# A change to a kernel

A Trainium2 kernel in raw Bass. Each change is traced through the code before it is run; then its result is given, and at the end why.

## The inputs

From the reference program:

~~~python
D_MODEL = 1024
BATCH = 1
SEQ = 256
DEPTH = 2
GRID_W = 64
CTX_LEN = 256
HEAD_DIM = 64
MIX_HEADS = D_MODEL // HEAD_DIM
A_Q_HEADS = MIX_HEADS // 2
A_KV_HEADS = A_Q_HEADS // 4
B_Q_HEADS = MIX_HEADS - A_Q_HEADS
B_KV_HEADS = B_Q_HEADS // 4
WINDOW = 128
BLOCK = 128
NA_ROWS = 8
NA_COLS = 16
NA_QCOLS = 16
NA_KCOLS = NA_QCOLS + NA_COLS
C_HEADS = D_MODEL // (2 * HEAD_DIM)
C_V_DIM = 2 * HEAD_DIM
D_FF = 4 * D_MODEL
ROPE_THETA = 10000.0
EPS = 1e-6
A_QW = A_Q_HEADS * HEAD_DIM
A_KVW = A_KV_HEADS * HEAD_DIM
B_QW = B_Q_HEADS * HEAD_DIM
B_KVW = B_KV_HEADS * HEAD_DIM
EVEN_WIDTHS = (A_QW, A_KVW, A_KVW, B_QW, B_KVW, B_KVW)
EVEN_IN = A_QW + 2 * A_KVW + B_QW + 2 * B_KVW
EVEN_OUT = A_QW + B_QW
C_QKW = C_HEADS * 2 * HEAD_DIM
C_VW = C_HEADS * C_V_DIM
ODD_IN = 2 * C_QKW + C_VW
A_HEADS = 6
A_NOPE = 64
A_ROPE = 32
A_V = 64
Q_LORA = 768
KV_LORA = 256
B_HEADS = 6
DILATED_PATTERNS = ((128, 1), (512, 4), (2048, 16))
C_HEADS_2 = 4
IDX_HEADS = 8
IDX_DIM = 64
def setup_inputs(seed=0):
    out = dict(first_inputs(seed))
    for name, value in second_inputs(seed + 1).items():
        if name != "x":
            out[name + "_2"] = value
    return out
def setup_inputs(seed=0):
    import zlib
    import numpy as np
    out = dict(_drawn_inputs(seed))
    spreads = {}
    factors = {'norm1_g': 5.11,
     'a_sink': 8.0,
     'b_rpb': 8.0,
     'lam_q1': 8.0,
     'lam_k1': 3.142,
     'lam_q2': 3.138,
     'subln_g': 6.192,
     'b_ada_2': 5.642,
     'q_norm_g_2': 8.0,
     'kv_norm_g_2': 8.0}
    for name, (base, spread) in spreads.items():
        noise = np.random.default_rng([zlib.crc32(name.encode()), seed]).standard_normal(out[name].shape)
        drawn = base * np.exp(spread * noise) if base else spread * noise
        out[name] = jnp.asarray(drawn.astype(out[name].dtype))
    for name, factor in factors.items():
        out[name] = (out[name] * factor).astype(out[name].dtype)
    return out
~~~

## The kernel

This version passes the check below. Parts that the changes do not touch are left out, as marked.

~~~python
import math
from contextlib import ExitStack
import concourse.bass as bass
import numpy as np
from concourse import mybir
F32 = mybir.dt.float32
F32R = mybir.dt.float32r
ALU = mybir.AluOpType
ACT = mybir.ActivationFunctionType
AX = mybir.AxisListType
P = 128
D = 1024
KT = D // P
N = 256
# ... lines 15 to 17 left out
ADA_N = 384
GROUP = 4 * ADA_N
QUARTERS = 4
# ... lines 21 to 25 left out
C_ID, C_ONE, C_RQ, C_RM = 0, 128, 256, 384
C_COS, C_SIN, C_COSM, C_SINM = 512, 768, 1024, 1280
C_WIN, C_NBR, C_CAU = 1536, 2048, 2560
# ... lines 29 to 34 left out
U_L0_OUT = L0_FM + 2
U_L0_MLP = U_L0_OUT + KT
MLP_UNITS = QUARTERS * 16
U_L1 = U_L0_MLP + MLP_UNITS
L1_FM = 16
U_L1_OUT = U_L1 + L1_FM + 8
U_L1_MLP = U_L1_OUT + KT
U_B2 = U_L1_MLP + MLP_UNITS
# ... lines 43 to 47 left out
def program(nc, wall, aall, const, prm, xin, rpb, ali, out):
    with ExitStack() as top:
# ... lines 50 to 52 left out
        def sem(name):
            if name not in sems:
                sems[name] = top.enter_context(nc.semaphore(name))
            return sems[name]
        ps = top.enter_context(nc.psum_tensor("ps", [P, 8, 512], F32))
        X = sb("X", [P, KT, 2 * N])
# ... lines 59 to 63 left out
        RS = sb("RS", [P, 512])
# ... lines 65 to 74 left out
        ones = cst[:, C_ONE:C_ONE + P]
        E = wk1[:, :, :].rearrange("p (g r) n -> p g r n", g=2)
        PT = wk2[:, :, :].rearrange("p (g r) n -> p g r n", g=2)
        SQ = wk1
        Y = wk2[:, 0:2, :]
        DG = RS[:, :].rearrange("p (g r n) -> p g r n", g=2, r=2)
        OS = RS[:, 0:N].rearrange("p (g n) -> p g n", g=2)
        DS = RS[:, N:2 * N].rearrange("p (g n) -> p g n", g=2)
# ... lines 83 to 93 left out
        s0 = ExitStack()
        Q0 = sb("Q0", [P, 8, 2 * N], F32, s0)
        K0 = sb("K0", [P, 2, 2, 2 * N], F32, s0)
        V0 = sb("V0", [P, 4, N], F32, s0)
        BI = sb("BI", [P, 2, 8, N], F32, s0)
        s0.close()
# ... lines 100 to 102 left out
        V1 = sb("V1", [P, 4, D], F32, s1)
# ... lines 104 to 115 left out
        GT = sb("GT", [P, KT, N], F32, b2)
# ... lines 117 to 122 left out
        MO = sb("MO", [P, 2, P], F32, b2)
        WI = sb("WI", [P, 2, 8], F32, b2)
        IX = sb("IX", [P, 384], F32, b2)
        M8 = sb("M8", [P, 16], F32, b2)
        PQ = sb("PQ", [P, 8, N], F32, b2)
        CQh = sb("CQh", [P, 8, N], F32R, b2)
        CQl = sb("CQl", [P, 8, N], F32R, b2)
# ... lines 130 to 141 stand in the diff
            return X[:, k, 0:T]
        def mod(scale_row, s, v, t0):
            return lambda k: SC[:, scale_row, k:k + 1], lambda k: adacol(s, v, t0 + k)
# ... lines 145 to 179 stand in the diff
            def __init__(self, T, rope, dst, rest=()):
                self.T, self.rope = T, rope
                self.dst = dst if isinstance(dst, list) else [(slice(0, dst.shape[0]), dst)]
                self.rest = rest
        class Proj:
            outs = 0
            ropes = 0
            def __init__(self, u0, tiles):
                self.u0, self.tiles = u0, tiles
                self.o0, self.r0 = Proj.outs, Proj.ropes
                Proj.outs += len(tiles)
                Proj.ropes += sum(t.rope is not None for t in tiles)
            def rope_index(self, i):
                return self.r0 + sum(t.rope is not None for t in self.tiles[:i])
# ... lines 194 to 218 left out
        p_a, p_b, V_B2, p_g, p_uq, p_uk, V_UV = [], [], [], [], [], [], []
        for l in range(2):
            u = U_B2 + l * B2_UNITS
            p_a.append(Proj(u, [Tile(256, None, PQ[:, i, :]) for i in range(8)] + [Tile(256, "m", KK[0:96, :])]))
# ... lines 223 to 234 left out
        class Job:
            def __init__(self, q, k, nk, bias, pre, post, v, dst, sink=None, diff=False, gate=None):
                self.q, self.k, self.nk, self.bias, self.pre, self.post = q, k, nk, bias, pre, post
                self.v, self.dst, self.sink, self.diff, self.gate = v, dst, sink, diff, gate
# ... lines 239 to 241 left out
        for kind in range(2):
            for i in range(4):
                for t in range(4):
# ... lines 245 to 251 left out
                    jobs.append(Job(
# ... lines 253 to 256 left out
                        dst=(Hh[:, 4 * kind + i, P * t:P * t + P], Hl[:, 4 * kind + i, P * t:P * t + P]),
                        sink=(2 * i if kind == 0 else None)))
        J_L0 = (0, len(jobs))
        for h in range(8):
            for t in range(2):
                jobs.append(Job(
# ... lines 263 to 265 left out
                    dst=(Hh[:, h, P * t:P * t + P], Hl[:, h, P * t:P * t + P]), diff=True))
        J_L1 = (J_L0[1], len(jobs))
        J_B2 = []
        for l in range(2):
            j0 = len(jobs)
            for i in range(3):
                for t in range(2):
                    jobs.append(Job(
# ... lines 274 to 278 left out
                        dst=(Gh[:, i, P * t:P * t + P], Gl[:, i, P * t:P * t + P]), gate=GT[:, i, P * t:P * t + P]))
            for i in range(3):
                for t in range(2):
                    jobs.append(Job(
# ... lines 283 to 286 left out
                        dst=(Gh[:, 3 + i, P * t:P * t + P], Gl[:, 3 + i, P * t:P * t + P]),
                        gate=GT[:, 3 + i, P * t:P * t + P]))
            for i in range(2):
                for t in range(2):
                    jobs.append(Job(
# ... lines 292 to 295 left out
                        dst=(Gh[:, 6 + i, P * t:P * t + P], Gl[:, 6 + i, P * t:P * t + P]),
                        gate=GT[:, 6 + i, P * t:P * t + P]))
            J_B2.append((j0, len(jobs)))
        GJOB = {g: n for n, g in enumerate(g for g in range(len(jobs)) if jobs[g].gate is not None)}
        HL = {}
        for g in range(len(jobs)):
# ... lines 302 to 308 stand in the diff
                if not isinstance(u, int) or u >= SLOTS:
                    sp.wait_ge(sem("w_lo"), u - (SLOTS - 1))
                src = wall[u] if isinstance(u, int) else wall[bass.ds(u, 1), :, :].rearrange("a p n -> p (a n)")
                sp.dma_start(raw[:, slot, :], src).then_inc(sem(f"w_landed{slot}"), 16)
            def ada_unit(a, slot):
                if not isinstance(a, int) or a >= ADA_SLOTS:
                    sp.wait_ge(sem("a_used"), a - (ADA_SLOTS - 1))
                src = aall[a] if isinstance(a, int) else aall[bass.ds(a, 1), :, :].rearrange("a p n -> p (a n)")
                sp.dma_start(aring[:, slot, :], src).then_inc(sem(f"a_landed{slot}"), 16)
            def mlp_loads(u0, a0):
                with sp.Fori(0, QUARTERS) as it:
                    for j in range(16):
                        weight(16 * it + (u0 + j), (u0 + j) % SLOTS)
                        if j % 2:
                            ada_unit(8 * it + (a0 + j // 2), (a0 + j // 2) % ADA_SLOTS)
# ... lines 324 to 327 left out
            sp.dma_start(X[:, :, :], xin).then_inc(sem("x_landed"), 16)
# ... lines 329 to 335 left out
            for u in range(SLOTS, U_L0_MLP):
# ... lines 337 to 341 left out
            mlp_loads(U_L0_MLP, 4 * KT)
            for u in range(U_L1, U_L1_MLP):
                weight(u, u % SLOTS)
            mlp_loads(U_L1_MLP, 8 * KT)
            for u in range(U_B2, UNITS):
                weight(u, u % SLOTS)
                if u == U_B2 + 8:
                    sp.wait_ge(sem("mlp_added"), 65)
# ... lines 350 to 353 left out
            sp.wait_ge(sem("modded"), norms["ln1"].t0 + 8)
            sp.dma_start(out, X[:, :, 0:N]).then_inc(sem("stored"), 16)
            sp.wait_ge(sem("stored"), 16)
        @block.scalar
        def _(act):
# ... lines 359 to 363 left out
            def ahead(u):
                if u + AHEAD < UNITS:
                    v = u + AHEAD
                    split_hi(v, v % SLOTS, v // SLOTS + 1)
            def ada_rows(g):
                act.wait_ge(sem("a_used"), 8 * g + 8)
# ... lines 370 to 383 stand in the diff
                    for c0, _, shift in n.streams:
                        c1 = min(c0 + N, n.T)
                        o, m = n.dst[0](k)[:, c0:c1], M[:, (n.t0 + k) % 2, c0:c1]
                        if n.keep or shift is None:
                            ins = act.activation(o, m, ACT.Copy)
# ... lines 389 to 391 left out
            def evac(pr, i):
                t, o = pr.tiles[i], pr.o0 + i
                act.wait_ge(sem("w_used"), pr.u0 + i + 1)
                bank = ps[:, o % 4, :]
                if t.rope is None:
                    for p, dst in t.dst:
                        ins = act.activation(dst, bank[p, 0:t.T], ACT.Copy)
                    ins.then_inc(sem("proj_out"), 1)
# ... lines 400 to 402 left out
                if r >= 2:
                    act.wait_ge(sem("rope_out"), r - 1)
                ins = act.activation(wk1[0:n, r % 2, 0:N], bank[0:n, 0:N], ACT.Copy)
                for p, dst in t.rest:
                    ins = act.activation(dst, bank[p, N:2 * N], ACT.Copy)
                ins.then_inc(sem("proj_out"), 1)
            def evac_v(u, o0, dsts):
                act.wait_ge(sem("w_used"), u + 1)
                for t, dst in enumerate(dsts):
                    act.activation(dst, ps[:, (o0 + t) % 4, 0:dst.shape[1]], ACT.Copy).then_inc(sem("proj_out"), 1)
            def attend(j0, j1):
                for s in range(j0, j1 + (6 if jobs[j0].diff else 4)):
                    if j0 <= s - 6 < j1 and jobs[s - 6].diff:
                        g = s - 6
                        act.wait_ge(sem("sub_tr"), g - j0 + 1)
                        act.activation(jobs[g].dst[0], ps[:, 5, 0:P], ACT.Identity, scale=SC[:, 12, 0:1])\
# ... lines 419 to 426 left out
                    if j0 <= s - 4 < j1:
                        g = s - 4
                        j = jobs[g]
                        if j.diff:
# ... lines 431 to 437 left out
                            act.activation(DS[:, g % 2, :], OS[:, g % 2, :], ACT.Square, accum_out=st[:, 11:12])\
                               .then_inc(sem("sub_sq"), 1)
                        elif j.gate is None:
                            act.wait_ge(sem("pv_done"), g + 1)
                            act.activation(j.dst[0], ps[:, 6 + g % 2, 0:P], ACT.Copy).then_inc(sem("o_hi"), 1)
                        else:
                            act.wait_ge(sem("o_m"), GJOB[g] + 1)
                            act.activation(j.dst[0], MO[:, g % 2, :], ACT.Copy).then_inc(sem("o_hi"), 1)
                    if s < j1:
# ... lines 447 to 450 left out
                        st = small[:, s % 4, :]
                        if j.sink is not None:
                            act.activation(st[:, 8:10], st[:, 8:10], ACT.Exp)
                        for r in range(2):
                            ins = act.activation(E[:, s % 2, r, 0:j.nk], ps[:, 2 * (s % 2) + r, 0:j.nk], ACT.Exp,
# ... lines 456 to 463 stand in the diff
                        if j < 8:
                            act.wait_ge(sem("w_used"), 16 * it + (u0 + j + 1))
                            act.wait_ge(sem("hid"), 8 * it + (h0 + j + 1))
# ... lines 467 to 473 stand in the diff
            for v in range(AHEAD):
                split_hi(v, v, 1)
            act.wait_ge(sem("lam_sum"), 1)
            act.activation(lam[:, 2:4], ps[:, 5, 0:2], ACT.Exp).then_inc(sem("lam_e"), 1)
            squares(norms["l0a"])
            for g in range(2):
                ada_rows(g)
            his(norms["l0a"])
            for i in range(L0_FM):
                ahead(U_L0 + i)
                evac(p_l0, i)
                if i == 5:
                    ada_rows(2)
            for h in range(2):
                ahead(U_L0 + L0_FM + h)
# ... lines 489 to 500 stand in the diff
                evac(p_l1, i)
            for c in range(4):
                u = U_L1 + L1_FM + 2 * c
                ahead(u)
# ... lines 505 to 516 stand in the diff
                for i in range(B2_FM1):
                    ahead(u0 + i)
                    evac(p_a[l], i)
                act.wait_ge(sem("rope_out"), p_a[l].r0 + 1)
                if l == 0:
# ... lines 522 to 525 left out
                squares(norms[f"q{l}"])
                squares(norms[f"kv{l}"])
                for i in range(4):
                    ahead(u0 + 9 + i)
                    evac(p_b[l], i)
                his(norms[f"q{l}"])
                for i in range(4, 7):
                    ahead(u0 + 9 + i)
                    evac(p_b[l], i)
                his(norms[f"kv{l}"])
                for i in range(7, B2_FM2):
                    ahead(u0 + 9 + i)
                    evac(p_b[l], i)
                for c in range(3):
                    u = u0 + 23 + 2 * c
                    ahead(u)
                    ahead(u + 1)
                    evac_v(u + 1, V_B2[l] + 2 * c + (8 if c else 0), [V2[:, t, N * c:N * c + N] for t in range(2)])
                    if c == 0:
                        act.wait_ge(sem("nlo"), norms[f"kv{l}"].h0 + 2)
                        for h in range(8):
                            act.wait_ge(sem("ix_ps"), 8 * l + h + 1)
                            act.activation(RI(h), ps[:, (O_IX[l] + h) % 4, 0:384], ACT.Relu, scale=0.125)\
                               .then_inc(sem("proj_out"), 1)
                for i in range(KT):
                    u = u0 + 29 + i
                    ahead(u)
                    act.wait_ge(sem("w_used"), u + 1)
                    bank = ps[:, (p_g[l].o0 + i) % 4, 0:N]
                    act.activation(PQ[:, i, :], bank, ACT.Tanh, scale=0.5)
                    act.activation(GT[:, i, :], bank, ACT.Copy, scale=0.5).then_inc(sem("proj_out"), 1)
                act.wait_ge(sem("ix_used"), 4 * (l + 1))
                for i in range(6):
                    ahead(u0 + 37 + i)
                    evac(p_uq[l], i)
                ahead(u0 + 43)
                act.wait_ge(sem("w_used"), u0 + 44)
                for i in range(3):
                    bank = ps[:, (p_uk[l] + i) % 4, 0:N]
                    act.activation(KA[0:64, 2 * i, :], bank[0:64, :], ACT.Copy)
                    act.activation(KA[0:64, 2 * i + 1, :], bank[64:128, :], ACT.Copy).then_inc(sem("proj_out"), 1)
                ahead(u0 + 44)
# ... lines 568 to 570 left out
                for i in range(KT):
                    ahead(u0 + 45 + i)
                squares(norms[f"ln{l}"])
# ... lines 574 to 576 left out
        def _(dve):
# ... lines 578 to 586 left out
            def ahead(u):
                if u + AHEAD < UNITS:
                    split_lo(u + AHEAD, (u + AHEAD) % SLOTS)
            def ada_cols(g, s, gl, vecs):
                dve.wait_ge(sem("ada_tr"), g + 1)
                src = ps[:, 7, 0:ADA_N].rearrange("p (c j r) -> p r j c", c=3, j=4)
                for v in vecs:
                    if isinstance(gl, int):
                        dst = ada[:, s, v, 12 * gl:12 * gl + 12]
                        bias = par[:, P_AB + 48 * s + 12 * gl:P_AB + 48 * s + 12 * gl + 12]
                    else:
                        dst = ada[:, s, v, bass.ds(12 * gl, 12)]
                        bias = par[:, bass.ds(12 * gl + (P_AB + 48 * s), 12)]
                    ins = dve.tensor_tensor(dst.rearrange("p (j c) -> p j c", j=4), src[:, v, :, :],
                                            bias.rearrange("p (j c) -> p j c", j=4), ALU.add)
                ins.then_inc(sem("ada_ready"), 1)
            def scale_row(row, s, v, t0, gain):
                src = ada[:, s, v, t0:t0 + 8]
                if gain is None:
                    link(dve.tensor_scalar(SC[:, row, :], src, 1.0, None, ALU.add))
# ... lines 607 to 613 stand in the diff
                dve.tensor_scalar(VR[:, 0, 0:n.T // P], VR[:, 0, 0:n.T // P], 1.0 / n.width, n.eps, ALU.mult, ALU.add)\
                   .then_inc(sem("var"), 1)
            def diagonals(n):
                dve.wait_ge(sem("rstd"), n.idx + 1)
                for t in range(n.T // P):
                    ins = dve.tensor_scalar(RS[:, P * t:P * t + P], ident, VR[:, 1, t:t + 1], None, ALU.mult)
                ins.then_inc(sem("diag"), 1)
            def modulate(n):
                root = ps[:, 7, :]
                def lo(k):
                    dve.wait_ge(sem("nhi"), n.h0 + k + 1)
                    m = M[:, (n.t0 + k) % 2, :]
                    for c0, _, shift in n.streams:
                        c1 = min(c0 + N, n.T)
                        h, o = n.dst[0](k)[:, c0:c1].bitcast(F32), n.dst[1](k)[:, c0:c1]
                        if n.keep or shift is None:
                            ins = dve.tensor_tensor(o, m[:, c0:c1], h, ALU.subtract)
                        else:
                            ins = dve.scalar_tensor_tensor(o, m[:, c0:c1], shift(k), h, ALU.add, ALU.subtract)
                    ins.then_inc(sem("nlo"), 1)
                dve.wait_ge(sem("spread"), n.idx + 1)
                for k in range(n.n):
                    t = n.t0 + k
                    if n.dst and n.h0 + k > 1:
                        dve.wait_ge(sem("nlo"), n.h0 + max(k - 1, 0))
                    src = n.src(k, n.T)
                    if n.keep:
                        x, g, b = n.keep[0](k), n.keep[1](k), n.keep[2]
                        ins = dve.scalar_tensor_tensor(x, src, g, root[:, 0:n.T], ALU.mult, ALU.mult)
                        if b is not None:
                            link(ins)
                            ins = dve.tensor_scalar(x, x, b(k), None, ALU.add)
                        if n.streams:
                            link(ins)
                            ins = dve.tensor_scalar(M[:, t % 2, 0:n.T], x, n.streams[0][1](k), n.streams[0][2](k),
                                                    ALU.mult, ALU.add)
                    else:
                        for c0, scale, _ in n.streams:
                            c1 = min(c0 + N, n.T)
                            ins = dve.scalar_tensor_tensor(M[:, t % 2, c0:c1], src[:, c0:c1], scale(k), root[:, c0:c1],
                                                           ALU.mult, ALU.mult)
                    ins.then_inc(sem("modded"), 1)
                    if n.dst and k:
                        lo(k - 1)
                if n.dst:
                    lo(n.n - 1)
            def rope(pr, i):
                t = pr.tiles[i]
# ... lines 662 to 664 left out
                if r >= 2:
                    dve.wait_ge(sem("rope_out"), r - 1)
                link(dve.tensor_tensor(wk1[0:n, 2 + r % 2, 0:N], wk1[0:n, r % 2, 0:N], cst[0:n, c:c + N], ALU.mult))
                link(dve.tensor_tensor(wk1[0:n, r % 2, 0:N], ps[0:n, 4 + r % 2, 0:N], cst[0:n, s:s + N], ALU.mult))
                for p, dst in t.dst:
                    ins = dve.tensor_tensor(dst, wk1[p, 2 + r % 2, 0:N], wk1[p, r % 2, 0:N], ALU.add)
                ins.then_inc(sem("rope_out"), 1)
            def steps(pr, lo, hi):
                for i in range(lo, hi):
                    ahead(pr.u0 + i)
                    if i and pr.tiles[i - 1].rope:
                        rope(pr, i - 1)
                if hi == len(pr.tiles) and pr.tiles[-1].rope:
                    rope(pr, hi - 1)
            def attend(j0, j1):
                for s in range(j0, j1 + (6 if jobs[j0].diff else 5)):
                    if j0 <= s - 6 < j1 and jobs[s - 6].diff:
                        g = s - 6
                        dve.wait_ge(sem("sub_hi"), g - j0 + 1)
                        dve.scalar_tensor_tensor(jobs[g].dst[1], ps[:, 5, 0:P], SC[:, 12, 0:1],
                                                 jobs[g].dst[0].bitcast(F32), ALU.mult, ALU.subtract)\
                           .then_inc(sem("sub_lo"), 1)
                    if j0 <= s - 5 < j1:
                        g = s - 5
                        j = jobs[g]
                        if not j.diff:
                            dve.wait_ge(sem("o_hi"), HL[g])
                            src = MO[:, g % 2, :] if j.gate is not None else ps[:, 6 + g % 2, 0:P]
                            dve.tensor_tensor(j.dst[1], src, j.dst[0].bitcast(F32), ALU.subtract)\
# ... lines 694 to 701 left out
                    if s < j1:
# ... lines 703 to 706 left out
                        if j.bias is not None:
                            nb = j.bias.shape[2]
                            w = ps[:, b0:b0 + 2, 0:nb]
                            if j.pre == 1.0:
                                link(dve.tensor_tensor(w, w, j.bias, ALU.add))
                            else:
                                link(dve.scalar_tensor_tensor(w, w, j.pre, j.bias, ALU.mult, ALU.add))
                        link(dve.tensor_reduce(st[:, 0:2], ps[:, b0:b0 + 2, 0:j.nk], AX.X, ALU.max))
# ... lines 715 to 722 left out
                    if j0 <= s - 1 < j1:
# ... lines 724 to 727 left out
                        if j.sink is not None:
                            link(dve.tensor_tensor(st[:, 4:6], st[:, 4:6], st[:, 8:10], ALU.add))
# ... lines 730 to 747 left out
            def index_heads(l, p):
                if p == 0:
                    dve.wait_ge(sem("proj_out"), O_IX[l])
                    link(dve.tensor_scalar(WI[:, :, :], V2[:, :, P:P + 8], 8 ** -0.5, None, ALU.mult))
                for h in (2 * p, 2 * p + 1):
                    dve.wait_ge(sem("proj_out"), O_IX[l] + h + 1)
                    for t in range(2):
                        sl = slice(KOFF[t], KOFF[t] + KLEN[t])
                        base = IX[:, sl] if h else cst[:, C_CAU + KOFF[t]:C_CAU + KOFF[t] + KLEN[t]]
# ... lines 757 to 772 left out
            def add_out(u0, o0, add):
                for i in range(KT):
                    ahead(u0 + i)
                    dve.wait_ge(sem("w_used"), u0 + i + 1)
                    add(i, ps[:, i % 4, :]).then_inc(sem("out_added"), 1)
            def gated(s, t0, T):
                def add(i, bank):
# ... lines 780 to 785 left out
            def mlp(u0, h0, T, s, g0, s_next, vecs):
                with dve.Fori(0, QUARTERS) as it:
                    def lo(j):
                        dve.wait_ge(sem("hid_h"), 8 * it + (h0 + j + 1))
                        dve.tensor_tensor(HIDl[:, j, 0:T], M[:, j % 2, 0:T], HIDh[:, j, 0:T].bitcast(F32),
                                          ALU.subtract).then_inc(sem("hid"), 1)
                    for j in range(16):
                        v = u0 + j + AHEAD
                        split_lo(16 * it + v, v % SLOTS)
                        if j < 8:
                            dve.wait_ge(sem("hid_r"), 8 * it + (h0 + j + 1))
                            dve.wait_ge(sem("hid"), 8 * it + (h0 + j + 1))
                            dve.tensor_tensor(M[:, j % 2, 0:T], Y[:, j % 2, 0:T], Y[:, j % 2, 0:T], ALU.mult)\
                               .then_inc(sem("hid_a"), 1)
                            dve.wait_ge(sem("hid_a"), 8 * it + (h0 + j + 1))
                            lo(j)
                        else:
                            i = j - 8
                            dve.wait_ge(sem("w_used"), 16 * it + (u0 + j + 1))
                            gated(s, 40, T)(i, ps[:, 2 + i % 2, :]).then_inc(sem("mlp_added"), 1)
                    ada_cols(1 * it + g0, s_next, it, vecs)
# ... lines 807 to 811 left out
            dve.memset(lam[:, 7:8], 0.0).then_inc(sem("mlp_added"), 1)
            dve.wait_ge(sem("silu_e"), 1)
            link(dve.tensor_scalar(stp[:, 1, :, :], stp[:, 0, :, :], 1.0, None, ALU.add))
# ... lines 815 to 825 left out
            link(dve.tensor_scalar(lam[:, 4:5], lam[:, 4:5], -LAM_INIT, None, ALU.add))
            variance(norms["l0a"])
            diagonals(norms["l0a"])
# ... lines 829 to 833 left out
            modulate(norms["l0a"])
# ... lines 835 to 837 left out
            for h in range(2):
                ahead(U_L0 + L0_FM + h)
# ... lines 840 to 843 left out
            add_out(U_L0_OUT, 0, gated(0, 16, 512))
            scale_row(2, 0, 0, 32, P_N2)
            scale_row(3, 0, 1, 32, P_N2)
            variance(norms["l0b"])
            diagonals(norms["l0b"])
            modulate(norms["l0b"])
            mlp(U_L0_MLP, 0, 512, 0, 4, 1, (0, 1))
# ... lines 851 to 854 left out
            variance(norms["l1a"])
            diagonals(norms["l1a"])
            modulate(norms["l1a"])
            steps(p_l1, 0, L1_FM)
            for v in range(8):
                ahead(U_L1 + L1_FM + v)
            attend(*J_L1)
            add_out(U_L1_OUT, 8, gated(1, 16, 256))
            variance(norms["l1b"])
            diagonals(norms["l1b"])
            modulate(norms["l1b"])
            mlp(U_L1_MLP, 32, 256, 1, 8, 2, (2,))
# ... lines 867 to 871 left out
            variance(norms["fin"])
            diagonals(norms["fin"])
            modulate(norms["fin"])
            for l in range(2):
                u0 = U_B2 + l * B2_UNITS
                steps(p_a[l], 0, B2_FM1)
# ... lines 878 to 888 left out
                for v in range(6):
                    ahead(u0 + 23 + v)
                    if v >= 2:
                        index_heads(l, v - 2)
                for i in range(KT):
                    ahead(u0 + 29 + i)
                    dve.wait_ge(sem("proj_out"), p_g[l].o0 + i + 1)
                    dve.scalar_tensor_tensor(GT[:, i, :], PQ[:, i, :], 1.0, GT[:, i, :], ALU.add, ALU.mult)
                    topk_round(l, i)
                steps(p_uq[l], 0, 6)
                ahead(u0 + 43)
                ahead(u0 + 44)
# ... lines 901 to 904 left out
                def add(i, bank, l=l):
                    x = X[:, i, 0:N]
                    link(dve.tensor_scalar(x, x, ALPHA, None, ALU.mult))
                    return dve.scalar_tensor_tensor(x, bank[:, 0:N], SC[:, 10 + l, i:i + 1], x, ALU.mult, ALU.add)
                add_out(u0 + 45, 16 + 8 * l, add)
                dve.wait_ge(sem("mean_sum"), l + 1)
                link(dve.tensor_scalar(RS[:, 0:N], ps[:, 7, 0:N], 1.0 / D, None, ALU.mult))
                for k in range(KT):
                    dve.tensor_tensor(X[:, k, 0:N], X[:, k, 0:N], RS[:, 0:N], ALU.subtract)\
                       .then_inc(sem("centred"), 1)
                variance(norms[f"ln{l}"])
                diagonals(norms[f"ln{l}"])
                modulate(norms[f"ln{l}"])
        @block.gpsimd
        def _(pool):
# ... lines 920 to 925 stand in the diff
                for g in range(j0, j1):
                    st = small[:, g % 4, :]
                    pool.wait_ge(sem("sub_sq"), g - j0 + 1)
                    pool.tensor_scalar(st[:, 12:13], st[:, 11:12], 1.0 / P, 1e-6, ALU.mult, ALU.add)\
                        .then_inc(sem("sub_var"), 1)
# ... lines 931 to 943 left out
            roots(norms["l0a"])
# ... lines 945 to 949 left out
            for t in range(2):
                ins = pool.tensor_tensor(BI[:, t, :, :], BI[:, t, :, :],
                                         cst[:, None, C_NBR + N * t:C_NBR + N * t + N].to_broadcast([P, 8, N]), ALU.add)
            ins.then_inc(sem("rpb_done"), 1)
            roots(norms["l0b"])
            roots(norms["l1a"])
            pool.wait_ge(sem("nlo"), norms["l1a"].h0 + 8)
# ... lines 957 to 959 left out
            roots(norms["l1b"])
            roots(norms["fin"])
            pool.wait_ge(sem("nlo"), norms["fin"].h0 + 8)
            zeros([lambda r: QZ[:, :, r, :], lambda r: KI[:, r, :]], "b2_zeros")
            pool.wait_ge(sem("b2_zeros"), 1)
            for l in range(2):
                pool.wait_ge(sem("rope_out"), p_a[l].r0 + 1)
                pool.tensor_copy(KA[64:96, :, :], KK[64:96, None, :].to_broadcast([32, 6, N])).then_inc(sem("kr_done"), 1)
                pool.wait_ge(sem("kr_done"), l + 1)
                roots(norms[f"q{l}"])
                roots(norms[f"kv{l}"])
                pool.wait_ge(sem("sel_done"), l + 1)
# ... lines 972 to 977 stand in the diff
            def mm3(o, a, b, first, last):
                pe.matmul(o, a[0], b[0], start=first, stop=False)
                pe.matmul(o, a[0], b[1], start=False, stop=False)
                return pe.matmul(o, a[1], b[0], start=False, stop=last)
            def wtile(slot, c0, n):
# ... lines 983 to 994 left out
                    pe.wait_ge(sem("ada_ready"), g)
                for c in range(3):
                    ins = pe.transpose(ps[:, 7, P * c:P * c + P], AR[:, P * c:P * c + P], ident)
                ins.then_inc(sem("ada_tr"), 1)
# ... lines 999 to 1009 stand in the diff
            def rot(pr, i):
                t = pr.tiles[i]
                if t.rope is None:
                    return
                r = pr.rope_index(i)
                n, c = (128, C_RQ) if t.rope == "q" else (96, C_RM)
                pe.wait_ge(sem("proj_out"), pr.o0 + i + 1)
                if r >= 2:
                    pe.wait_ge(sem("rope_out"), r - 1)
                pe.matmul(ps[0:n, 4 + r % 2, 0:N], cst[0:n, c:c + n], wk1[0:n, r % 2, 0:N], start=True, stop=True)\
                  .then_inc(sem("rope_rot"), 1)
            def project(pr, lo, hi, x, kts=KT, ready=None, after=None):
                for i in range(lo, hi):
                    u, o, t = pr.u0 + i, pr.o0 + i, pr.tiles[i]
                    pe.wait_ge(sem("w_lo"), u + 1)
                    if o >= 4:
                        pe.wait_ge(sem("proj_out"), o - 3)
                    for k in range(kts):
                        if i == 0 and ready is not None:
                            pe.wait_ge(sem("nlo"), ready + k + 1)
# ... lines 1030 to 1036 left out
                if hi == len(pr.tiles):
                    rot(pr, hi - 1)
            def values(u, o0, toks, x, after=None):
                for half in range(2):
                    pe.wait_ge(sem("w_lo"), u + half + 1)
                    for t in range(toks):
                        o = o0 + t
                        if half == 0:
                            pe.wait_ge(sem("proj_out"), o - 3)
# ... lines 1046 to 1053 left out
            def attend(j0, j1):
                for s in range(j0, j1 + (5 if jobs[j0].diff else 3)):
# ... lines 1056 to 1078 left out
                    if j0 <= s - 3 < j1:
# ... lines 1080 to 1084 left out
                        if g - 2 >= j0:
                            if j.diff:
                                pe.wait_ge(sem("sub_sq"), g - 2 - J_L1[0] + 1)
                            elif j.gate is None:
# ... lines 1089 to 1110 left out
            def project_out(u0, o0, T, x):
                for i in range(KT):
                    u = u0 + i
                    pe.wait_ge(sem("w_lo"), u + 1)
                    if i >= 4:
                        pe.wait_ge(sem("out_added"), o0 + i - 3)
# ... lines 1117 to 1120 left out
            def mlp(u0, h0, T, ready, a0, g0):
                for k in range(KT):
                    pe.wait_ge(sem("nlo"), ready + k + 1)
                with pe.Fori(0, QUARTERS) as it:
                    for j in range(16):
                        pe.wait_ge(sem("w_lo"), 16 * it + (u0 + j + 1))
                        i = j % 8
                        if j < 8:
                            if j >= 2:
                                pe.wait_ge(sem("hid"), 8 * it + (2 + h0 + j - 1))
                        elif i >= 2:
                            pe.wait_ge(sem("mlp_added"), 8 * it + (1 + h0 + i - 1))
                        else:
                            pe.wait_ge(sem("mlp_added"), 8 * it + (1 + h0))
                        for k in range(KT):
                            if j == 8:
                                pe.wait_ge(sem("hid"), 8 * it + (2 + h0 + k + 1))
                            b = ((Hh, Hl) if j < 8 else (HIDh, HIDl))
                            ins = mm3(ps[:, 2 * (j // 8) + j % 2, 0:T], wtile((u0 + j) % SLOTS, P * k, P),
                                      (b[0][:, k, 0:T], b[1][:, k, 0:T]), k == 0, k == KT - 1)
                        ins.then_inc(sem("w_used"), 1)
                        if j % 2:
                            a = a0 + j // 2
                            ada_mm(None, j // 2, a % ADA_SLOTS, 2 * it + (a // ADA_SLOTS + 1), 1 * it + g0)
                    ada_turn(1 * it + g0)
# ... lines 1146 to 1152 left out
            pe.matmul(ps[:, 5, 0:2], ones, lam[:, 0:2], start=True, stop=True).then_inc(sem("lam_sum"), 1)
            sums(norms["l0a"])
# ... lines 1155 to 1161 left out
            spread(norms["l0a"])
# ... lines 1163 to 1167 left out
            project(p_l0, 0, L0_FM, Hx, ready=norms["l0a"].h0, after=ada_between)
            values(U_L0 + L0_FM, V_L0, 4, Hx, after=lambda h: ada_between(L0_FM + h))
            ada_turn(3)
            pe.wait_ge(sem("proj_out"), V_L0 + 4)
            pe.wait_ge(sem("rope_out"), 5)
# ... lines 1173 to 1176 left out
            project_out(U_L0_OUT, 0, 512, Hx)
            sums(norms["l0b"])
            spread(norms["l0b"])
            mlp(U_L0_MLP, 0, 512, norms["l0b"].h0, 4 * KT, 4)
            pe.wait_ge(sem("ada_ready"), 8)
            sums(norms["l1a"])
            spread(norms["l1a"])
            project(p_l1, 0, L1_FM, Hx, ready=norms["l1a"].h0)
            for c in range(4):
                values(U_L1 + L1_FM + 2 * c, V_L1 + 4 * c, 4, Hx)
            pe.wait_ge(sem("proj_out"), V_L1 + 16)
            pe.wait_ge(sem("rope_out"), p_l1.r0 + 16)
# ... lines 1189 to 1191 left out
            project_out(U_L1_OUT, 8, 256, Hx)
            sums(norms["l1b"])
            spread(norms["l1b"])
            mlp(U_L1_MLP, 32, 256, norms["l1b"].h0, 8 * KT, 8)
            pe.wait_ge(sem("ada_ready"), 12)
            sums(norms["fin"])
            spread(norms["fin"])
            for l in range(2):
                u0 = U_B2 + l * B2_UNITS
                project(p_a[l], 0, B2_FM1, Gx, ready=norms["fin" if l == 0 else "ln0"].h0)
# ... lines 1202 to 1204 left out
                spread(norms[f"q{l}"])
# ... lines 1206 to 1208 left out
                spread(norms[f"kv{l}"])
# ... lines 1210 to 1212 left out
                for h in range(8):
                    o = O_IX[l] + h
                    pe.wait_ge(sem("proj_out"), o - 3)
# ... lines 1216 to 1221 left out
                project(p_uq[l], 0, 6, Cx, kts=6, ready=norms[f"q{l}"].h0)
                pe.wait_ge(sem("nlo"), norms[f"kv{l}"].h0 + 2)
                u = u0 + 43
                pe.wait_ge(sem("w_lo"), u + 1)
                for m in range(3):
                    o = p_uk[l] + m
                    pe.wait_ge(sem("proj_out"), o - 3)
# ... lines 1229 to 1234 left out
                for t in range(2):
                    o = V_UV[l] + t
                    pe.wait_ge(sem("proj_out"), o - 3)
                    for k in range(2):
                        ins = mm3(ps[:, o % 4, 0:384], (Cx[0](6 + k)[:, P * t:P * t + P], Cx[1](6 + k)[:, P * t:P * t + P]),
                                  wtile(u % SLOTS, 384 * k, 384), k == 0, k == 1)
                ins.then_inc(sem("w_used"), 1)
                pe.wait_ge(sem("proj_out"), V_UV[l] + 2)
                pe.wait_ge(sem("rope_out"), p_uq[l].r0 + 6)
                pe.wait_ge(sem("kr_done"), l + 1)
# ... lines 1245 to 1254 stand in the diff
    k, n = w.shape
    u = w.reshape(k // P, P, n // P, P).transpose(2, 1, 0, 3).reshape(n // P, P, k)
    return np.concatenate([u, np.zeros((n // P, P, 1024 - k), w.dtype)], axis=2) if k < 1024 else u
def value_units(w):
    c = w.shape[1] // N
    return w.reshape(2, 4, P, c, N).transpose(3, 0, 2, 1, 4).reshape(2 * c, P, 1024)
def mlp_units(w1, w2):
    parts = []
    for q in range(QUARTERS):
# ... lines 1264 to 1355 left out
def kernel(**inputs):
# ... lines 1357 to 1374 left out
    return r.results[0]["out"].transpose(2, 1, 0).reshape(1, N, D)
~~~

## The check

Each version is built for the chip and then run in the instruction-level simulator with its race detector on. The run must end, and the outputs must be finite and agree with the reference within bounds. A version can fail by a data race, a semaphore race, a deadlock, NaN or inf, wrong values, a read of memory that it has not written, or a refusal by the build. The simulator fills memory that was never written with NaN and refuses most reads of bytes that still belong to an earlier tile.

## Change 1, to the kernel above

~~~diff
--- before.py
+++ after.py
@@ -130,12 +130,14 @@
         b2.close()
         KOFF, KLEN = (0, P), (P, 2 * P)
         class Norm:
-            def __init__(self, src, n, T, width, streams, dst, eps=1e-6, keep=None, ready=()):
+            def __init__(self, src, n, T, width, streams, dst, eps=1e-6, keep=None, ready=None,
+                         direct=False):
                 self.src, self.n, self.T, self.width, self.eps = src, n, T, width, eps
                 self.streams = streams
                 self.dst = dst
                 self.keep = keep
                 self.ready = ready
+                self.direct = direct
         def adacol(s, v, t):
             return ada[:, s, v, t:t + 1]
         def xt(k, T):
@@ -145,35 +147,39 @@
         Hd = (lambda k: Hh[:, k, :], lambda k: Hl[:, k, :])
         Hdx = (lambda k: Hh[:, k, 0:N], lambda k: Hl[:, k, 0:N])
         Gd = (lambda k: Gh[:, k, :], lambda k: Gl[:, k, :])
-        x_in = [("x_landed", 16)]
+        def counted(name, base):
+            return lambda k: [(name, base + k + 1)]
         norms = {}
-        norms["l0a"] = Norm(xt, 8, 512, D, [(0, *mod(0, 0, 0, 0)), (N, *mod(1, 0, 1, 0))], Hd, ready=x_in)
+        norms["l0a"] = Norm(xt, 8, 512, D, [(0, *mod(0, 0, 0, 0)), (N, *mod(1, 0, 1, 0))], Hd, direct=True,
+                            ready=lambda k: [("x_landed", 16)])
         norms["l0b"] = Norm(xt, 8, 512, D, [(0, *mod(2, 0, 0, 24)), (N, *mod(3, 0, 1, 24))], Hd,
-                            ready=[("out_added", 8)])
+                            ready=counted("out_added", 0))
         norms["l1a"] = Norm(xt, 8, 512, D, [(0, *mod(4, 1, 0, 0)), (N, *mod(5, 1, 1, 0))], Hd,
-                            ready=[("mlp_added", 33)])
-        norms["l1b"] = Norm(xt, 8, 256, D, [(0, *mod(6, 1, 0, 24))], Hdx, ready=[("out_added", 16)])
-        norms["fin"] = Norm(xt, 8, 256, D, [(0, *mod(8, 2, 2, 0))], Gd, ready=[("mlp_added", 65)],
+                            ready=counted("mlp_added", 25))
+        norms["l1b"] = Norm(xt, 8, 256, D, [(0, *mod(6, 1, 0, 24))], Hdx, ready=counted("out_added", 8))
+        norms["fin"] = Norm(xt, 8, 256, D, [(0, *mod(8, 2, 2, 0))], Gd, ready=counted("mlp_added", 57),
                             keep=(lambda k: X[:, k, 0:N], lambda k: par[:, P_FIN + k:P_FIN + k + 1], None))
         for l in range(2):
             norms[f"q{l}"] = Norm(lambda k, T: PQ[:, k, 0:T], 6, 256, 768,
                                   [(0, lambda k, l=l: par[:, P_QN + 6 * l + k:P_QN + 6 * l + k + 1], None)],
                                   (lambda k: CQh[:, k, :], lambda k: CQl[:, k, :]),
-                                  ready=[])
+                                  ready=lambda k: [])
             norms[f"kv{l}"] = Norm(lambda k, T: PQ[:, 6 + k, 0:T], 2, 256, 256,
                                    [(0, lambda k, l=l: par[:, P_KVN + 2 * l + k:P_KVN + 2 * l + k + 1], None)],
                                    (lambda k: CQh[:, 6 + k, :], lambda k: CQl[:, 6 + k, :]),
-                                   ready=[])
+                                   ready=lambda k: [])
             norms[f"ln{l}"] = Norm(xt, 8, 256, D, [(0, *mod(9, 2, 2, 24))] if l == 0 else [],
-                                   Gd if l == 0 else None, eps=1e-5, ready=[("centred", 8 * (l + 1))],
+                                   Gd if l == 0 else None, eps=1e-5, ready=counted("centred", 8 * l), direct=True,
                                    keep=(lambda k: X[:, k, 0:N],
                                          lambda k, l=l: par[:, P_LNG + 8 * l + k:P_LNG + 8 * l + k + 1],
                                          lambda k, l=l: par[:, P_LNB + 8 * l + k:P_LNB + 8 * l + k + 1]))
         order = ["l0a", "l0b", "l1a", "l1b", "fin", "q0", "kv0", "ln0", "q1", "kv1", "ln1"]
-        tiles = split_tiles = 0
+        tiles = split_tiles = added = 0
         for idx, name in enumerate(order):
             n = norms[name]
             n.t0, n.h0, n.idx = tiles, split_tiles, idx
+            n.s0 = added
+            added += not n.direct
             tiles += n.n
             split_tiles += n.n if n.dst else 0
         class Tile:
@@ -302,7 +308,7 @@
             HL[g] = sum(1 for j in jobs[:g + 1] if not j.diff)
         block = top.enter_context(nc.Block())
         for l in range(2):
-            norms[f"q{l}"].ready = [("proj_out", p_a[l].o0 + 9), ("rope_out", p_a[l].r0 + 1)]
+            norms[f"q{l}"].ready = lambda k, l=l: [("proj_out", p_a[l].o0 + 9), ("rope_out", p_a[l].r0 + 1)]
         @block.sync
         def _(sp):
             def weight(u, slot):
@@ -370,14 +376,16 @@
                 if not isinstance(g, int) or g:
                     act.wait_ge(sem("ada_tr"), g)
                 act.activation(AR[:, :], ps[:, 6, 0:ADA_N], ACT.Copy).then_inc(sem("ar_ready"), 1)
+            def square(n, k):
+                for name, value in n.ready(k):
+                    act.wait_ge(sem(name), value)
+                t = n.t0 + k
+                if t >= 4:
+                    act.wait_ge(sem("sq_used"), t - 3)
+                act.activation(SQ[:, t % 4, 0:n.T], n.src(k, n.T), ACT.Square).then_inc(sem("sq"), 1)
             def squares(n):
-                for name, value in n.ready:
-                    act.wait_ge(sem(name), value)
                 for k in range(n.n):
-                    t = n.t0 + k
-                    if t >= 4:
-                        act.wait_ge(sem("ss"), t - 3)
-                    act.activation(SQ[:, t % 4, 0:n.T], n.src(k, n.T), ACT.Square).then_inc(sem("sq"), 1)
+                    square(n, k)
             def his(n):
                 for k in range(n.n):
                     act.wait_ge(sem("modded"), n.t0 + k + 1)
@@ -456,8 +464,8 @@
                                                  bias=st[:, 2 + r:3 + r], scale=j.post,
                                                  accum_out=st[:, 4 + r:5 + r])
                         ins.then_inc(sem("x_done"), 1)
-            def mlp(u0, h0, T, g0):
-                with act.Fori(0, QUARTERS) as it:
+            def mlp(u0, h0, T, g0, n):
+                def quarter(it, last=None):
                     for j in range(16):
                         v = u0 + j + AHEAD
                         split_hi(16 * it + v, v % SLOTS, 4 * it + (v // SLOTS + 1))
@@ -467,7 +475,20 @@
                             act.activation(Y[:, j % 2, 0:T], ps[:, j % 2, 0:T], ACT.Relu).then_inc(sem("hid_r"), 1)
                             act.wait_ge(sem("hid_r"), 8 * it + (h0 + j + 1))
                             act.activation(HIDh[:, j, 0:T], Y[:, j % 2, 0:T], ACT.Square).then_inc(sem("hid_h"), 1)
+                        elif last and j > 8:
+                            square(last, j - 9)
+                    if last:
+                        square(last, 7)
                     ada_rows(1 * it + g0)
+                with act.Fori(0, QUARTERS - 1) as it:
+                    quarter(it)
+                quarter(QUARTERS - 1, n)
+            def out_proj(u0, n):
+                for i in range(KT):
+                    ahead(u0 + i)
+                    if i:
+                        square(n, i - 1)
+                square(n, KT - 1)
             act.wait_ge(sem("par_landed"), 16)
             act.activation(stp[:, 0, :, :], par[:, P_CV:P_CV + 24].rearrange("p (k v) -> p k v", v=3), ACT.Exp,
                            scale=-1.0).then_inc(sem("silu_e"), 1)
@@ -489,12 +510,9 @@
             evac_v(U_L0 + L0_FM + 1, V_L0, [V0[:, t, :] for t in range(4)])
             ada_rows(3)
             attend(*J_L0)
-            for i in range(KT):
-                ahead(U_L0_OUT + i)
-            squares(norms["l0b"])
+            out_proj(U_L0_OUT, norms["l0b"])
             his(norms["l0b"])
-            mlp(U_L0_MLP, 0, 512, 4)
-            squares(norms["l1a"])
+            mlp(U_L0_MLP, 0, 512, 4, norms["l1a"])
             his(norms["l1a"])
             for i in range(L1_FM):
                 ahead(U_L1 + i)
@@ -505,12 +523,9 @@
                 ahead(u + 1)
                 evac_v(u + 1, V_L1 + 4 * c, [V1[:, t, N * c:N * c + N] for t in range(4)])
             attend(*J_L1)
-            for i in range(KT):
-                ahead(U_L1_OUT + i)
-            squares(norms["l1b"])
+            out_proj(U_L1_OUT, norms["l1b"])
             his(norms["l1b"])
-            mlp(U_L1_MLP, 32, 256, 8)
-            squares(norms["fin"])
+            mlp(U_L1_MLP, 32, 256, 8, norms["fin"])
             his(norms["fin"])
             for l in range(2):
                 u0 = U_B2 + l * B2_UNITS
@@ -607,7 +622,10 @@
                 else:
                     link(dve.scalar_tensor_tensor(SC[:, row, :], src, 1.0, par[:, gain:gain + 8], ALU.add, ALU.mult))
             def variance(n):
-                dve.wait_ge(sem("ss"), n.t0 + n.n)
+                if n.direct:
+                    dve.wait_ge(sem("sq_used"), n.t0 + n.n)
+                else:
+                    dve.wait_ge(sem("ss"), n.s0 + 1)
                 for t in range(n.T // P):
                     link(dve.tensor_tensor_reduce(RS[:, P * t:P * t + P], ps[:, 7, P * t:P * t + P], ident, 1.0, 0.0,
                                                   ALU.mult, ALU.add, VR[:, 0, t:t + 1]))
@@ -920,6 +938,16 @@
             def root(dst, src, T):
                 return pool.tensor_tensor(dst, src, mhalf[:, 0:1].to_broadcast([P, T]), ALU.pow)
             def roots(n):
+                if not n.direct:
+                    acc = RS[:, 0:n.T]
+                    pool.wait_ge(sem("spread"), n.idx)
+                    for k in range(1, n.n):
+                        t = n.t0 + k
+                        pool.wait_ge(sem("sq"), t + 1)
+                        prev = acc if k > 1 else SQ[:, n.t0 % 4, 0:n.T]
+                        pool.tensor_tensor(acc, prev, SQ[:, t % 4, 0:n.T], ALU.add)\
+                            .then_inc(sem("sq_used"), 2 if k == 1 else 1)
+                        pool.wait_ge(sem("sq_used"), t + 1)
                 pool.wait_ge(sem("var"), n.idx + 1)
                 root(VR[:, 1, 0:n.T // P], VR[:, 0, 0:n.T // P], n.T // P).then_inc(sem("rstd"), 1)
             def sub_roots(j0, j1):
@@ -972,6 +1000,11 @@
                 pool.wait_ge(sem("ali_landed"), 16 * (l + 1))
                 pool.tensor_tensor(AL[:, 6:10, :], AL[:, 6:10, :], SEL[:, None, :].to_broadcast([P, 4, 384]), ALU.add)\
                     .then_inc(sem("sb_done"), 1)
+                for k in range(1, KT):
+                    pool.wait_ge(sem("out_added"), 16 + 8 * l + k + 1)
+                    prev = RS[:, 0:N] if k > 1 else X[:, 0, 0:N]
+                    pool.tensor_tensor(RS[:, 0:N], prev, X[:, k, 0:N], ALU.add).then_inc(sem("tile_summed"), 1)
+                    pool.wait_ge(sem("tile_summed"), 7 * l + k)
                 roots(norms[f"ln{l}"])
         @block.tensor
         def _(pe):
@@ -999,11 +1032,15 @@
             def sums(n):
                 if n.idx:
                     pe.wait_ge(sem("modded"), n.t0)
+                if not n.direct:
+                    pe.wait_ge(sem("sq_used"), n.t0 + n.n)
+                    pe.matmul(ps[:, 7, 0:n.T], ones, RS[:, 0:n.T], start=True, stop=True).then_inc(sem("ss"), 1)
+                    return
                 for k in range(n.n):
                     t = n.t0 + k
                     pe.wait_ge(sem("sq"), t + 1)
                     pe.matmul(ps[:, 7, 0:n.T], ones, SQ[:, t % 4, 0:n.T], start=(k == 0), stop=(k == n.n - 1))\
-                      .then_inc(sem("ss"), 1)
+                      .then_inc(sem("sq_used"), 1)
             def spread(n):
                 pe.wait_ge(sem("diag"), n.idx + 1)
                 pe.matmul(ps[:, 7, 0:n.T], ones, RS[:, 0:n.T], start=True, stop=True).then_inc(sem("spread"), 1)
@@ -1245,10 +1282,8 @@
                 attend(*J_B2[l])
                 pe.wait_ge(sem("o_lo"), HL[J_B2[l][1] - 1])
                 project_out(u0 + 45, 16 + 8 * l, 256, Gx)
-                for k in range(KT):
-                    pe.wait_ge(sem("out_added"), 16 + 8 * l + k + 1)
-                    ins = pe.matmul(ps[:, 7, 0:N], ones, X[:, k, 0:N], start=(k == 0), stop=(k == KT - 1))
-                ins.then_inc(sem("mean_sum"), 1)
+                pe.wait_ge(sem("tile_summed"), 7 * (l + 1))
+                pe.matmul(ps[:, 7, 0:N], ones, RS[:, 0:N], start=True, stop=True).then_inc(sem("mean_sum"), 1)
                 sums(norms[f"ln{l}"])
                 spread(norms[f"ln{l}"])
 def feature_units(w):
~~~

### Trace

1. Hunks in order.
 - Norm: gains `direct`; `ready` becomes a function of k.
 - Norm table: per-tile `ready` via `counted` on out_added, mlp_added and centred; l0a and ln are direct. `n.s0` numbers the non-direct norms.
 - q `ready` is reassigned as a lambda.
 - ACT: `square(n, k)`, with slot reuse on `sq_used` instead of `ss`.
 - ACT `mlp`: three looped quarters plus one unrolled with squares; new `out_proj`; separate `squares` calls removed.
 - DVE `variance`: waits on `sq_used` or `ss`.
 - Pool `roots`: accumulates SQ tiles into RS. Before each ln, Pool sums X tiles into RS (`tile_summed`).
 - PE `sums`: one matmul from RS into bank 7, or eight as before. The mean becomes one matmul.

2. Numbering. With l0a 0, l0b 8, l1a 16, l1b 24, fin 32, q0 40, kv0 46, ln0 48, q1 56, kv1 62 and ln1 64, `t0` counts tiles. `s0` is 0, 1, 2, 3 for l0b to fin, 4 and 5 for q0 and kv0, 6 and 7 for q1 and kv1. Each non-direct `sums` adds one to `ss`, so `dve.wait_ge(sem("ss"), n.s0 + 1)` names exactly that norm's matmul.

3. `counted` bases. `out_added` runs 1..8 for L0, 9..16 for L1, then 17..24 and 25..32, so bases 0 and 8 give tile k its own add. `mlp_added` starts at 1 from `dve.memset(lam[:, 7:8], 0.0)`. Quarter 3 of the first MLP gives 1+24+1..1+24+8 = 26..33, and base 25 asks 26..33. The second gives 58..65, and base 57 asks 58..65. `centred` with base 8l fits one increment per k. Earlier quarters cannot satisfy these values.

4. SQ ring. `act.wait_ge(sem("sq_used"), t - 3)` needs tiles up to t-4 consumed. Pool's first add of a norm consumes two tiles and adds 2, later ones add 1. For l1a: k=1, t=17 takes the count 16→18 and `pool.wait_ge(sem("sq_used"), t + 1)` asks 18; k=7 asks 24. ACT's t=20 asks 17, met by the +2. For kv0, t=46 asks 43 and t=47 asks 44; q0's Pool chain reaches 46 unaided. kv has only k=1, 46→48. The slot is `SQ[:, n.t0 % 4]`: kv0 uses slots 2 and 3. No count sticks.
 Is an increment of 2 legal on a compute instruction? The Trainium skill's overview says compute semaphores increment by 1, beside DMA's 16. The sentence reads as the customary step; no printed line shows a refusal of 2. A small doubt stays.

5. Two engines increment `sq_used`. Could a wait be met by the wrong one? PE brings it to 8 in l0a. Pool's l0b starts after `pool.wait_ge(sem("spread"), n.idx)` = 1, which PE issues after l0a's sums and after DVE's diagonals. kv0 to ln0: the non-direct `sums` makes PE wait for `sq_used` 48, so its own ln0 increments follow. ln0 to q1: Pool waits `spread` 8, which is ln0's. Every handover is ordered, and DVE's direct wait (8, 56, 72) sees only PE's last value.

6. RS hazards in `roots`. RS is also DG, OS and DS. Does Pool overwrite RS while attention uses it? For l1b, `spread` 3 is early, but Pool also needs `sq` 26, hence ACT's squares, hence `out_added` 10, hence DVE past its `attend` and PE's out projection. PE issues that projection after its attention matmuls, and the Trainium skill's TensorE page states that matmuls complete in program order. ACT writes DS before `out_proj`. For l1a, `spread` 2 is the last reader and the printed MLP lines touch Y, M, HID and X, not RS. For kv0, `spread` 6 holds Pool until q0's diagonals have been read. After the matmul, DVE's `variance` writes RS only after `ss`. Pool's in-place chain waits on its own completion each trip, so no trip relies on core order.

7. ACT's unrolled quarter. `square(last, j - 9)` at j=9..15 gives k=0..6, then k=7. At j=9 ACT waits `mlp_added` 26, which DVE posts at j=8 after `split_lo` for j=8, whose hi part ACT did at its j=8. So ACT stays one behind DVE. For k=7, both splits of j=15 are issued. Then `ada_rows(7)`: PE reaches its `ada_turn` after j=15, DVE's `ada_cols` follows the adds; nothing before them needs its `ar_ready`. With `it` = 3 the integers 16*3+v, 4*3+… and 8*3+h0+j+1 equal the looped values. The body of `split_hi` is left out; other calls already pass it integers. Three trips plus one give the same 16*4 units. SQ is wk1, while Y is wk2, so squares do not touch Y. `gated` is partly left out and cannot be examined for temporaries.

8. `out_proj`. At i=1 ACT does `ahead(u0 + 1)`, then waits `out_added` base+1. DVE's add 0 needs its `ahead(u0)`, already served. PE at i=4 needs `out_added` o0+1, already independent of ACT's later splits. `square` at k=4 needs Pool's `sq_used`: Pool is at `roots(l0b)` or `roots(l1b)`, having passed work that ended before or with attention. No cycle.

9. X overlap. ACT squares X tile k while DVE adds tile k+1: different columns. The next X write by DVE for fin (`keep`) follows `spread`, which follows `ss`, Pool and `sq`. For ln, squares of k run beside centring of k+1; DVE reads RS there while PE writes bank 7. DVE's only bank 7 read, the 1/D scaling, is inside `link` and precedes the first `centred`. `variance` rewrites RS from the same engine after the centring reads, as its `sq_used` wait needs all eight squares.

10. Mean on Pool. l=0: k=1 waits `out_added` 18, so X0 and X1 are final; writes RS, `tile_summed` 1; k=7 gives 7. l=1: 7*1+k gives 8..14. PE waits 7 then 14. RS's previous users are kv's spread and the attention diagonals, ordered through PE's projection and `out_added`. Pool sits here after `sb_done`, which attention uses, and does not hold it back. DVE overwrites RS and X only after `mean_sum`, which follows Pool's last read. The bank 7 readers of attention are closed by PE's wait for `o_lo`.

11. Bank 7 for `sums`. PE keeps `modded` n.t0, and `ada_ready` 8 and 12 stand before l1a and fin, so `ada_cols` has finished its reads. The start and stop flags suit a single matmul, whose ones-times-RS sums over partitions what the eight matmuls summed. Operands are F32 in SBUF; Pool touches no PSUM.

12. Forecast: no failing path appears. The riskiest new access is Pool's accumulation in RS, which aliases attention scratch; `pool.wait_ge(sem("sq"), t + 1)` together with the `spread` wait closes it. What remains is the increment of 2 and the unseen bodies. A pass is expected.

Verdict before the run: it passes the check (chance of passing: 84 in 100).

### Result

The version passed the check.

## Why change 1 passed

A near version failed with a data race:

~~~text
RaceCondition: Single-core race (core 0)
WRITE(RS) without proper synchronization with prior op WRITE(RS) which is Pool instruction #106, but this WRITE is only synchronized with Pool instructions through #105.
Prior Instruction I-6909 :  PL TensorTensor out=[dt.float32@RS_set:[[512, 128], [1, 256]]] in=[dt.float32@wk1_set+1024:[[2048, 128], [1, 256]], dt.float32@wk1_set+1536:[[2048, 128], [1, 256]]] op=AluOpType.add  update:S[sq_used]+=2
[cut]
~~~

From that version to this one:

~~~diff
--- before.py
+++ after.py
@@ -941,4 +941,5 @@
                 if not n.direct:
                     acc = RS[:, 0:n.T]
+                    pool.wait_ge(sem("spread"), n.idx)
                     for k in range(1, n.n):
                         t = n.t0 + k
~~~

The weakest point is Pool's sum in RS, since RS also holds the diagonals that PE spreads. It breaks most easily between `squares(norms[f"q{l}"])` and `squares(norms[f"kv{l}"])`, which ACT issues back to back. The kv squares need only `sq_used` values that the q sum reaches unaided, so Pool's `sq` wait can already be met when `roots(norms[f"q{l}"])` ends. Only `pool.wait_ge(sem("spread"), n.idx)` then holds Pool; for kv0 it asks 6, which q0's spread gives.

The near version lacks that line. Its message names a 256-wide Pool add into RS from wk1 at 1024 and 1536, which are slots 2 and 3 of 512, with `sq_used` += 2. A kv norm's only add fits: tiles 46 and 47, or 62 and 63. The later write is cut off. It is likely DVE's `diagonals` of the q norm, ordered after Pool only through `rstd`, whose root comes just before that add; that fits #105 and #106. Nothing orders the two writes.

The deciding rule is in the code and the message: a write to RS must be ordered with the other engine's write to the same bytes. With the line, Pool's add follows PE's spread, which waits on `diag`.

The trace in hindsight. The forecast was right. Step 6 decided it: "`spread` 6 holds Pool until q0's diagonals have been read", and that is the line whose absence raced. Step 11 is false in "what the eight matmuls summed" as a statement for every non-direct norm: q had six tiles and kv two; the sum is still the same. The other numbers recount correctly, among them the ring counts of step 4, the bases of step 3 and 8..14 in step 10.

The increment of 2 doubted in step 4 got through the build and the simulator; that settles nothing for the chip. Step 7 rested on left-out lines, the bodies of `split_hi` and `gated`; the pass meets both doubts in the simulator.

To carry over. When a sum moves to another engine and into a scratch buffer that also holds a later stage's data, check the case where two users follow back to back: the new first write must wait for the previous user's last read, and not only for its own inputs.
